# MLP second projection: new block schedule with four Winograd blocks, one block type whose low weight half is formed by an accumulating DMA, and a larger DMA scratch

A Trainium2 kernel in Tile, reviewed for correctness before it was run.

## The reference

~~~python
import math
import jax, jax.numpy as jnp
from jax import lax
import numpy as np
D_MODEL = 2048
BATCH = 1
SEQ = 256
DEPTH = 2
N_EVEN = (DEPTH + 1) // 2
N_ODD = DEPTH // 2
CONV_DIM = D_MODEL // 2
CONV_GROUPS = 16
CONV_WIDTH = 3
DIFF_HEADS = 8
DIFF_D = (D_MODEL // 2) // (2 * DIFF_HEADS)
DIFF_V = 2 * DIFF_D
DIFF_QK = DIFF_HEADS * 2 * DIFF_D
HYB_IN = 3 * CONV_DIM + 2 * DIFF_QK + DIFF_HEADS * DIFF_V
HYB_OUT = CONV_DIM + DIFF_HEADS * DIFF_V
FOX_HEADS = 16
FOX_D = D_MODEL // FOX_HEADS
FOX_IN = 3 * D_MODEL + FOX_HEADS
D_FF = 4 * D_MODEL
Q_BLOCK = 128
EPS = 1e-6
kernel_name = "hybrid_shortconv_diffattn_fox_sqrelu"
def _rmsnorm(x, g):
    xf = x.astype(jnp.float32)
    y = xf * lax.rsqrt(jnp.mean(xf * xf, axis=-1, keepdims=True) + EPS)
    return (y * g.astype(jnp.float32)).astype(x.dtype)
def _split(a, sizes):
    idx = [int(s) for s in np.cumsum(sizes)[:-1]]
    return jnp.split(a, idx, axis=-1)
def _causal_conv(u, w):
    c = u.shape[-1]
    return lax.conv_general_dilated(
        u, w[:, None, :].astype(u.dtype), window_strides=(1,),
        padding=[(CONV_WIDTH - 1, 0)], dimension_numbers=("NWC", "WIO", "NWC"),
        feature_group_count=c)
def _causal_mask(i, seq):
    q_pos = i * Q_BLOCK + jnp.arange(Q_BLOCK)
    k_pos = jnp.arange(seq)
    return k_pos[None, :] <= q_pos[:, None]
def _block_sweep(fn, seq):
    out = lax.map(fn, jnp.arange(seq // Q_BLOCK))
    nb, b, qb, h, e = out.shape
    return jnp.moveaxis(out, 0, 1).reshape(b, nb * qb, h, e)
def _diff_attention(q, k, v, lam, seq):
    scale = DIFF_D ** -0.5
    def block(i):
        qb = lax.dynamic_slice_in_dim(q, i * Q_BLOCK, Q_BLOCK, axis=1)
        s = jnp.einsum("bqhmd,bkhmd->bhmqk", qb, k,
                       preferred_element_type=jnp.float32) * scale
        s = jnp.where(_causal_mask(i, seq), s, -jnp.inf)
        p = jax.nn.softmax(s, axis=-1)
        pd = p[:, :, 0] - lam * p[:, :, 1]
        return jnp.einsum("bhqk,bkhe->bqhe", pd.astype(v.dtype), v)
    return _block_sweep(block, seq)
def _forgetting_attention(q, k, v, logf, seq):
    c = jnp.transpose(jnp.cumsum(logf, axis=1), (0, 2, 1))
    scale = FOX_D ** -0.5
    def block(i):
        qb = lax.dynamic_slice_in_dim(q, i * Q_BLOCK, Q_BLOCK, axis=1)
        c_q = lax.dynamic_slice_in_dim(c, i * Q_BLOCK, Q_BLOCK, axis=2)
        s = jnp.einsum("bqhd,bkhd->bhqk", qb, k,
                       preferred_element_type=jnp.float32) * scale
        s = s + (c_q[..., :, None] - c[..., None, :])
        s = jnp.where(_causal_mask(i, seq), s, -jnp.inf)
        p = jax.nn.softmax(s, axis=-1)
        return jnp.einsum("bhqk,bkhd->bqhd", p.astype(v.dtype), v)
    return _block_sweep(block, seq)
def _conv_diff_mixer(h, w_in, conv_w, dq_g, dk_g, lq1, lk1, lq2, lk2, subln_g, w_out, layer_idx):
    b, t, _ = h.shape
    proj = h @ w_in
    gate_b, gate_c, u, q, k, v = _split(
        proj, [CONV_DIM, CONV_DIM, CONV_DIM, DIFF_QK, DIFF_QK, DIFF_HEADS * DIFF_V])
    y_conv = gate_b * _causal_conv(gate_c * u, conv_w)
    q = _rmsnorm(q.reshape(b, t, DIFF_HEADS, 2, DIFF_D), dq_g)
    k = _rmsnorm(k.reshape(b, t, DIFF_HEADS, 2, DIFF_D), dk_g)
    v = v.reshape(b, t, DIFF_HEADS, DIFF_V)
    lam_init = 0.8 - 0.6 * math.exp(-0.3 * layer_idx)
    f32 = jnp.float32
    lam = (jnp.exp(jnp.sum(lq1.astype(f32) * lk1.astype(f32)))
           - jnp.exp(jnp.sum(lq2.astype(f32) * lk2.astype(f32))) + lam_init)
    o = _diff_attention(q, k, v, lam, t)
    o = _rmsnorm(o, subln_g) * (1.0 - lam_init)
    o = o.astype(h.dtype).reshape(b, t, DIFF_HEADS * DIFF_V)
    return jnp.concatenate([y_conv, o], axis=-1) @ w_out
def _fox_mixer(h, w_in, b_f, q_g, k_g, w_out):
    b, t, _ = h.shape
    proj = h @ w_in
    q, k, v, f = _split(proj, [D_MODEL, D_MODEL, D_MODEL, FOX_HEADS])
    q = _rmsnorm(q.reshape(b, t, FOX_HEADS, FOX_D), q_g)
    k = _rmsnorm(k.reshape(b, t, FOX_HEADS, FOX_D), k_g)
    v = v.reshape(b, t, FOX_HEADS, FOX_D)
    logf = jax.nn.log_sigmoid(f.astype(jnp.float32) + b_f.astype(jnp.float32))
    o = _forgetting_attention(q, k, v, logf, t)
    return o.reshape(b, t, D_MODEL) @ w_out
def _sqrelu_mlp(h, w1, w2):
    return jnp.square(jax.nn.relu(h @ w1)) @ w2
def setup_inputs(seed: int = 0) -> dict:
    key = jax.random.key(seed)
    ks = jax.random.split(key, 20)
    nrm = jax.random.normal
    f32 = jnp.float32
    D = D_MODEL
    return {
        "x": nrm(ks[0], (BATCH, SEQ, D), f32),
        "norm1_g": 1.0 + 0.02 * nrm(ks[1], (DEPTH, D), f32),
        "norm2_g": 1.0 + 0.02 * nrm(ks[2], (DEPTH, D), f32),
        "hyb_w_in": nrm(ks[3], (N_EVEN, D, HYB_IN), f32) * D ** -0.5,
        "hyb_conv_w": nrm(ks[4], (N_EVEN, CONV_WIDTH, CONV_DIM), f32) * CONV_WIDTH ** -0.5,
        "hyb_dq_g": 1.0 + 0.02 * nrm(ks[5], (N_EVEN, DIFF_D), f32),
        "hyb_dk_g": 1.0 + 0.02 * nrm(ks[6], (N_EVEN, DIFF_D), f32),
        "hyb_lq1": 0.1 * nrm(ks[7], (N_EVEN, DIFF_D), f32),
        "hyb_lk1": 0.1 * nrm(ks[8], (N_EVEN, DIFF_D), f32),
        "hyb_lq2": 0.1 * nrm(ks[9], (N_EVEN, DIFF_D), f32),
        "hyb_lk2": 0.1 * nrm(ks[10], (N_EVEN, DIFF_D), f32),
        "hyb_subln_g": 1.0 + 0.02 * nrm(ks[11], (N_EVEN, DIFF_V), f32),
        "hyb_w_out": nrm(ks[12], (N_EVEN, HYB_OUT, D), f32) * HYB_OUT ** -0.5,
        "fox_w_in": nrm(ks[13], (N_ODD, D, FOX_IN), f32) * D ** -0.5,
        "fox_b_f": 3.0 + 0.5 * nrm(ks[14], (N_ODD, FOX_HEADS), f32),
        "fox_q_g": 1.0 + 0.02 * nrm(ks[15], (N_ODD, FOX_D), f32),
        "fox_k_g": 1.0 + 0.02 * nrm(ks[16], (N_ODD, FOX_D), f32),
        "fox_w_out": nrm(ks[17], (N_ODD, D, D), f32) * D ** -0.5,
        "mlp_w1": nrm(ks[18], (DEPTH, D, D_FF), f32) * D ** -0.5,
        "mlp_w2": nrm(ks[19], (DEPTH, D_FF, D), f32) * D_FF ** -0.5,
    }
def reference(x, norm1_g, norm2_g, hyb_w_in, hyb_conv_w, hyb_dq_g, hyb_dk_g,
              hyb_lq1, hyb_lk1, hyb_lq2, hyb_lk2, hyb_subln_g, hyb_w_out,
              fox_w_in, fox_b_f, fox_q_g, fox_k_g, fox_w_out, mlp_w1, mlp_w2):
    for l in range(DEPTH):
        h = _rmsnorm(x, norm1_g[l])
        j = l // 2
        if l % 2 == 0:
            x = x + _conv_diff_mixer(h, hyb_w_in[j], hyb_conv_w[j], hyb_dq_g[j], hyb_dk_g[j],
                                     hyb_lq1[j], hyb_lk1[j], hyb_lq2[j], hyb_lk2[j],
                                     hyb_subln_g[j], hyb_w_out[j], l)
        else:
            x = x + _fox_mixer(h, fox_w_in[j], fox_b_f[j], fox_q_g[j], fox_k_g[j], fox_w_out[j])
        h = _rmsnorm(x, norm2_g[l])
        x = x + _sqrelu_mlp(h, mlp_w1[l], mlp_w2[l])
    return x
_drawn_inputs = setup_inputs
def setup_inputs(seed=0):
    import zlib
    import numpy as np
    out = dict(_drawn_inputs(seed))
    spreads = {}
    factors = {'norm2_g': 2.74,
     'hyb_dq_g': 5.763,
     'hyb_dk_g': 5.745,
     'hyb_lk1': 200.0,
     'hyb_lq2': 8.0,
     'hyb_lk2': 8.0,
     'hyb_subln_g': 5.418,
     'fox_q_g': 105.232,
     'fox_k_g': 105.605,
     'hyb_lq1': 64.0,
     'fox_b_f': 26.384}
    for name, (base, spread) in spreads.items():
        noise = np.random.default_rng([zlib.crc32(name.encode()), seed]).standard_normal(out[name].shape)
        drawn = base * np.exp(spread * noise) if base else spread * noise
        out[name] = __import__('jax').numpy.asarray(drawn.astype(out[name].dtype))
    for name, factor in factors.items():
        out[name] = (out[name] * factor).astype(out[name].dtype)
    return out
~~~

## The kernel before

This version passed the check below.

~~~python
import math
from contextlib import ExitStack
import concourse.bass as bass
import concourse.tile as tile
from concourse import mybir
from concourse._compat import with_exitstack
F32 = mybir.dt.float32
F32R = mybir.dt.float32r
AF = mybir.ActivationFunctionType
ALU = mybir.AluOpType
AX = mybir.AxisListType
PSUM = bass.MemoryType.PSUM
DRAM = bass.MemoryType.DRAM
P = 128
D = 2048
KT = D // P
CW = 512
NCH = D // CW
EPS = 1e-6
NEG = -1e30
@with_exitstack
def trunk_kernel(
    ctx: ExitStack,
    tc: tile.TileContext,
    x, norm1_g, norm2_g, hyb_w_in, hyb_conv_w, hyb_dq_g, hyb_dk_g,
    hyb_lq1, hyb_lk1, hyb_lq2, hyb_lk2, hyb_subln_g, hyb_w_out,
    fox_w_in, fox_b_f, fox_q_g, fox_k_g, fox_w_out, mlp_w1, mlp_w2, eye,
    out,
):
    nc = tc.nc
    const = ctx.enter_context(tc.tile_pool(name="const", bufs=1))
    resid = ctx.enter_context(tc.tile_pool(name="resid", bufs=1))
    actp = ctx.enter_context(tc.tile_pool(name="actp", bufs=9))
    wraw = ctx.enter_context(tc.tile_pool(name="wraw", bufs=3))
    wspl = ctx.enter_context(tc.tile_pool(name="wspl", bufs=3))
    qkv = ctx.enter_context(tc.tile_pool(name="qkv", bufs=2))
    work = ctx.enter_context(tc.tile_pool(name="work", bufs=2))
    small = ctx.enter_context(tc.tile_pool(name="small", bufs=2))
    dram = ctx.enter_context(tc.tile_pool(name="dram", bufs=1, space=DRAM))
    accp = ctx.enter_context(tc.tile_pool(name="accp", bufs=4, space=PSUM))
    tpp = ctx.enter_context(tc.tile_pool(name="tpp", bufs=4, space=PSUM))
    xall = resid.tile([P, NCH, 2, CW], F32, name="xr")
    xr = [xall[:, n] for n in range(NCH)]
    xv = x[0].rearrange("(t p) d -> p t d", p=P)
    ident = const.tile([P, P], F32, name="ident")
    nc.scalar.dma_start(ident, eye)
    grow = work.tile([P, 2 * P], F32, name="y")[:32, :P]
    nc.sync.dma_start(grow, norm1_g.rearrange("l (k p) -> (l k) p", p=P))
    for t in range(2):
        nc.sync.dma_start(xr[0][:, t, :], xv[:, t, 0:CW])
    nc.scalar.preload_act_table_set("natural_log_exp_and_others")
    g1 = const.tile([P, 32], F32, name="g1")
    ps = tpp.tile([P, CW], F32, name="tp")
    nc.tensor.transpose(ps[:, :32], grow, ident[:32, :32])
    nc.scalar.copy(g1, ps[:, :32])
    NROW = 61
    sv = const.tile([P, NROW], F32, name="sv")
    def gcol(which, l, kt):
        c = l * KT + kt
        return g1[:, c:c + 1] if which == 0 else sv[:, c:c + 1]
    pending = []
    late = []
    def flush():
        while late:
            late.pop(0)()
    def step():
        while pending:
            try:
                next(pending[0])
                return True
            except StopIteration:
                pending.pop(0)
        return False
    def until(done):
        while not done():
            assert step()
    def rsqrt(out_t, ss, inv_n, n):
        v = small.tile([P, n], F32, name=f"rv{n}")
        nc.vector.tensor_scalar(v, ss, inv_n, EPS, ALU.mult, ALU.add)
        y = small.tile([P, n], F32, name=f"ry{n}")
        nc.scalar.activation(y, v, AF.Ln)
        nc.scalar.activation(y, y, AF.Exp, scale=-0.5)
        t = small.tile([P, n], F32, name=f"rt{n}")
        nc.vector.tensor_tensor(t, y, y, ALU.mult)
        nc.vector.scalar_tensor_tensor(t, t, -0.5, v, ALU.mult, ALU.mult)
        nc.vector.scalar_tensor_tensor(out_t, t, 1.5, y, ALU.add, ALU.mult)
    class ActT:
        def __init__(self, row):
            self.row = row
            self.left = 4
            self.both = actp.tile([P, 4, 2, 2 * P], F32R, name="act")
            self.hi = self.both[:, :, 0, :]
            self.lo = self.both[:, :, 1, :]
        def split(self, sel, src, scalar, n):
            hi, lo = self.hi[sel], self.lo[sel]
            if scalar is None:
                nc.scalar.copy(hi, src)
                nc.vector.tensor_tensor(lo, src, hi.bitcast(F32), ALU.subtract)
            else:
                nc.scalar.activation(hi, src, AF.Copy, scale=scalar)
                nc.vector.scalar_tensor_tensor(lo, src, scalar, hi.bitcast(F32), ALU.mult, ALU.subtract)
            self.left -= n
    def split_w(src, shape=(4, CW), parts=1):
        n = src.shape[1]
        wh = wspl.tile([P, *shape], F32R, name="wh")[:, :n]
        wl = wspl.tile([P, *shape], F32R, name="wl")[:, :n]
        for i in range(parts):
            s = slice(i * n // parts, (i + 1) * n // parts)
            nc.scalar.copy(wh[:, s], src[:, s])
            nc.vector.tensor_tensor(wl[:, s], src[:, s], wh[:, s].bitcast(F32), ALU.subtract)
        return wh, wl
    def gemm(acts, w, c0, first=False):
        acc = []
        total = 4 * len(acts)
        i = 0
        for ai, a in enumerate(acts):
            raw = wraw.tile([P, 4, CW], F32, name="raw")
            src = w[a.row:a.row + CW, c0:c0 + CW].rearrange("(k p) n -> p k n", p=P)
            if first and ai == 0:
                for h in range(2):
                    nc.sync.dma_start(raw[:, 2 * h:2 * h + 2, :], src[:, 2 * h:2 * h + 2, :])
            else:
                nc.sync.dma_start(raw, src)
            wh, wl = split_w(raw, parts=2 if first else 1)
            if i == 0:
                flush()
                acc += [accp.tile([P, CW], F32, name="acc") for _ in range(2)]
            until(lambda: a.left <= 0)
            for h in range(2):
                for t in range(2):
                    ts = slice(t * P, (t + 1) * P)
                    for k in (2 * h, 2 * h + 1):
                        st, sp = i + k == 0, i + k == total - 1
                        nc.tensor.matmul(acc[t], a.hi[:, k, ts], wh[:, k, :], start=st, stop=False)
                        nc.tensor.matmul(acc[t], a.hi[:, k, ts], wl[:, k, :], start=False, stop=False)
                        nc.tensor.matmul(acc[t], a.lo[:, k, ts], wh[:, k, :], start=False, stop=sp)
                step()
            i += 4
        return acc
    class Norm:
        def __init__(self, which, l):
            self.which, self.l = which, l
            self.ss = small.tile([P, 2, NCH], F32, name="nss", bufs=3)
            self.acts = [ActT(n * CW) for n in range(NCH)]
            self.rstd = None
        def chunk(self, n):
            a = self.acts[n]
            for j in range(4):
                ps = tpp.tile([P, CW], F32, name="tp")
                for t in range(2):
                    nc.tensor.transpose(ps[:, t * P:(t + 1) * P], xr[n][:, t, j * P:(j + 1) * P], ident)
                a.split((slice(None), j), ps[:, :2 * P], gcol(self.which, self.l, 4 * n + j), 1)
                if j == 1:
                    yield
            for t in range(2):
                junk = work.tile([P, CW], F32, name="junk")
                nc.scalar.activation(junk, xr[n][:, t, :], AF.Square, accum_out=self.ss[:, t, n:n + 1])
            if n == NCH - 1:
                s = small.tile([P, 2], F32, name="nsum")
                nc.vector.tensor_reduce(s, self.ss, AX.X, ALU.add)
                self.rstd = small.tile([P, 2], F32, name="rstd", bufs=3)
                rsqrt(self.rstd, s, 1.0 / D, 2)
            yield
        def finish(self):
            until(lambda: self.rstd is not None)
        def r(self, t):
            self.finish()
            return self.rstd[:, t:t + 1]
    qk_tile = []
    def proj(nm, w, c0, name, first=False):
        acc = gemm(nm.acts, w, c0, first)
        if name == "q":
            qk_tile.append(qkv.tile([P, 4, CW], F32, name="qk"))
        o = qkv.tile([P, 2, CW], F32, name="v") if name == "v" else \
            qk_tile[-1][:, (0 if name == "q" else 2):(2 if name == "q" else 4), :]
        for t in range(2):
            nc.scalar.activation(o[:, t, :], acc[t], AF.Copy, scale=nm.r(t))
        return o
    lam_init = 0.8 - 0.6 * math.exp(-0.3 * 0)
    gains = const.tile([P, 3], F32, name="gains")
    mask = const.tile([P, 3 * P], F32, name="mask")
    ones = const.tile([P, P], F32, name="ones")
    triu = const.tile([P, P], F32, name="triu")
    nlam = const.tile([P, 1], F32, name="nlam")
    bfb = const.tile([P, 16], F32, name="bfb")
    GP = 16 * 32 + 96
    gw = const.tile([P, KT, 16], F32, name="gw")
    gws = const.tile([P, GP], F32R, name="gws")
    def setup():
        rows = work.tile([P, 2 * P], F32, name="y")[:, :P]
        lv = work.tile([P, 12 * P], F32, name="ob", bufs=1)[:, :2 * P].rearrange("p (v d) -> p v d", v=4)
        nc.scalar.dma_start(rows[0:32], norm2_g.rearrange("l (k p) -> (l k) p", p=P))
        nc.scalar.dma_start(rows[32:56], hyb_conv_w[0].rearrange("w (k p) -> (w k) p", p=P))
        for c in range(0, P, 64):
            nc.scalar.dma_start(rows[56:57, c:c + 64], hyb_dq_g)
            nc.scalar.dma_start(rows[57:58, c:c + 64], hyb_dk_g)
        nc.scalar.dma_start(rows[58:59], hyb_subln_g)
        nc.scalar.dma_start(rows[59:60], fox_q_g)
        nc.scalar.dma_start(rows[60:61], fox_k_g)
        for i, v in enumerate((hyb_lq1, hyb_lk1, hyb_lq2, hyb_lk2)):
            nc.scalar.dma_start(lv[:, i, :], v.broadcast_to([P, 64]))
        nc.scalar.dma_start(bfb, fox_b_f.broadcast_to([P, 16]))
        nc.scalar.dma_start(gw, fox_w_in[0, :, 3 * D:3 * D + 16].rearrange("(k p) n -> p k n", p=P))
        nc.gpsimd.memset(mask, 0.0)
        for b in (0, 2):
            nc.gpsimd.affine_select(
                out=mask[:, b * P:(b + 1) * P], in_=mask[:, b * P:(b + 1) * P], pattern=[[-1, P]],
                compare_op=ALU.is_ge, fill=NEG, base=0, channel_multiplier=1)
        nc.gpsimd.memset(ones, 1.0)
        nc.gpsimd.affine_select(
            out=triu, in_=ones, pattern=[[1, P]], compare_op=ALU.is_ge, fill=0.0, base=0,
            channel_multiplier=-1)
        yield
        yield
        ps = tpp.tile([P, CW], F32, name="tp")
        nc.tensor.transpose(ps[:, :NROW], rows[:NROW, :], ident[:NROW, :NROW])
        nc.vector.tensor_copy(sv, ps[:, :NROW])
        nc.vector.scalar_tensor_tensor(gains[:, 0:1], sv[:, 56:57], 64.0 ** -0.5, sv[:, 57:58], ALU.mult, ALU.mult)
        nc.vector.scalar_tensor_tensor(gains[:, 1:2], sv[:, 59:60], 128.0 ** -0.5, sv[:, 60:61], ALU.mult, ALU.mult)
        nc.vector.tensor_scalar(gains[:, 2:3], sv[:, 58:59], 1.0 - lam_init, None, ALU.mult)
        yield
        lp = work.tile([P, 2, P], F32, name="y")[:, :, :64]
        nc.vector.tensor_tensor(lp, lv[:, 0::2, :], lv[:, 1::2, :], ALU.mult)
        ls = small.tile([P, 2], F32, name="ls", bufs=1)
        nc.vector.tensor_reduce(ls, lp, AX.X, ALU.add)
        nc.scalar.activation(ls, ls, AF.Exp)
        nc.vector.tensor_tensor(nlam, ls[:, 1:2], ls[:, 0:1], ALU.subtract)
        nc.vector.tensor_scalar(nlam, nlam, -lam_init, None, ALU.add)
        yield
    def head_norm(tiles, hd):
        g = CW // hd
        m = len(tiles) * 2 * g
        ss = small.tile([P, m], F32, name=f"hss{m}")
        for i, q in enumerate(tiles):
            for t in range(2):
                sq = work.tile([P, CW], F32, name="junk")
                nc.scalar.activation(sq, q[:, t, :], AF.Square)
                nc.vector.tensor_reduce(
                    ss[:, (2 * i + t) * g:(2 * i + t + 1) * g],
                    sq.rearrange("p (h d) -> p h d", d=hd), AX.X, ALU.add)
            yield
        rs = small.tile([P, m], F32, name=f"hrs{m}")
        rsqrt(rs, ss, 1.0 / hd, m)
        for i, q in enumerate(tiles):
            for t in range(2):
                v = q[:, t, :].rearrange("p (h d) -> p h d", d=hd)
                s = rs[:, (2 * i + t) * g:(2 * i + t + 1) * g]
                nc.vector.tensor_tensor(v, v, s.unsqueeze(2).broadcast_to([P, g, hd]), ALU.mult)
        yield
    def qk_transposed(q, k, h, gain):
        ps = tpp.tile([P, CW], F32, name="tp")
        hs = slice(h * P, (h + 1) * P)
        for i, s in enumerate((q, k)):
            for t in range(2):
                o = (2 * i + t) * P
                nc.tensor.transpose(ps[:, o:o + P], s[:, t, hs], ident)
        qk = work.tile([P, 2, 2 * P], F32, name="qkT")
        nc.scalar.activation(qk[:, 0, :], ps[:, :2 * P], AF.Copy, scale=gain)
        nc.vector.tensor_copy(qk[:, 1, :], ps[:, 2 * P:])
        return qk
    SEG = (slice(0, P), slice(P, 3 * P))
    def prob_transposed(p):
        ps = tpp.tile([P, CW], F32, name="tp")
        for b in range(3):
            nc.tensor.transpose(ps[:, b * P:(b + 1) * P], p[:, b * P:(b + 1) * P], ident)
        pT = work.tile([P, 3 * P], F32, name="pT")
        nc.scalar.copy(pT, ps[:, :3 * P])
        return pT
    STAGES = [("T", 0), ("S", 0), ("T", 1), ("S", 1), ("P", 0), ("T", 2), ("A", 0), ("S", 2),
              ("P", 1), ("T", 3), ("A", 1), ("S", 3), ("P", 2), ("A", 2), ("P", 3), ("A", 3)]
    def diff_attention(q, k, v, a):
        yield from head_norm((q, k), 64)
        o = work.tile([P, 12 * P], F32, name="ob", bufs=1)[:, :2 * CW].rearrange("p (t d) -> p t d", t=2)
        qk, pr, pT = {}, {}, {}
        for stage, h in STAGES:
            hs = slice(h * P, (h + 1) * P)
            if stage == "T":
                qk[h] = qk_transposed(q, k, h, gains[:, 0:1])
            elif stage == "S":
                s = work.tile([P, 2, 3 * P], F32, name="s")
                for m in range(2):
                    ms = slice(64 * m, 64 * m + 64)
                    ps = tpp.tile([P, CW], F32, name="tp")
                    nc.tensor.matmul(ps[:, 0:P], qk[h][ms, 0, 0:P], qk[h][ms, 1, 0:P], start=True, stop=True)
                    nc.tensor.matmul(
                        ps[:, P:3 * P], qk[h][ms, 0, P:2 * P], qk[h][ms, 1, :], start=True, stop=True)
                    nc.vector.tensor_tensor(s[:, m, :], ps[:, :3 * P], mask, ALU.add)
                mx = small.tile([P, 2, 2], F32, name="mx")
                rs = small.tile([P, 2, 2], F32, name="rs")
                for t in range(2):
                    nc.vector.tensor_reduce(mx[:, t, :], s[:, :, SEG[t]], AX.X, ALU.max, negate=True)
                for t in range(2):
                    for m in range(2):
                        nc.scalar.activation(
                            s[:, m, SEG[t]], s[:, m, SEG[t]], AF.Exp, bias=mx[:, t, m:m + 1],
                            accum_out=rs[:, t, m:m + 1])
                ri = small.tile([P, 2, 2], F32, name="ri")
                nc.vector.reciprocal(ri, rs)
                nc.vector.tensor_scalar(ri[:, :, 1], ri[:, :, 1], nlam, None, ALU.mult)
                for t in range(2):
                    nc.vector.tensor_scalar(s[:, 1, SEG[t]], s[:, 1, SEG[t]], ri[:, t, 1:2], None, ALU.mult)
                    nc.vector.scalar_tensor_tensor(
                        s[:, 0, SEG[t]], s[:, 0, SEG[t]], ri[:, t, 0:1], s[:, 1, SEG[t]], ALU.mult, ALU.add)
                pr[h] = s[:, 0, :]
            elif stage == "P":
                pT[h] = prob_transposed(pr[h])
            else:
                po = tpp.tile([P, CW], F32, name="tp")
                nc.tensor.matmul(po[:, 0:P], pT[h][:, 0:P], v[:, 0, hs], start=True, stop=True)
                nc.tensor.matmul(po[:, P:2 * P], pT[h][:, P:2 * P], v[:, 0, hs], start=True, stop=False)
                nc.tensor.matmul(po[:, P:2 * P], pT[h][:, 2 * P:3 * P], v[:, 1, hs], start=False, stop=True)
                nc.scalar.copy(o[:, :, hs], po[:, :2 * P].rearrange("p (t d) -> p t d", t=2))
            yield
        yield from head_norm((o,), P)
        for h in range(0, 4, 2):
            ps = tpp.tile([P, CW], F32, name="tp")
            for j in range(2):
                for t in range(2):
                    c = (2 * j + t) * P
                    nc.tensor.transpose(ps[:, c:c + P], o[:, t, (h + j) * P:(h + j + 1) * P], ident)
            a.split((slice(None), slice(h, h + 2)), ps.rearrange("p (k t) -> p k t", k=2), gains[:, 2:3], 2)
            yield
    def conv_mixer(c, u, b, half, a):
        for t in range(2):
            nc.vector.tensor_tensor(c[:, t, :], c[:, t, :], u[:, t, :], ALU.mult)
        yield
        for j in range(4):
            js = slice(j * P, (j + 1) * P)
            ps = tpp.tile([P, CW], F32, name="tp")
            for i, s in enumerate((c, b)):
                for t in range(2):
                    o = (2 * i + t) * P
                    nc.tensor.transpose(ps[:, o:o + P], s[:, t, js], ident)
            z = work.tile([P, 2 * P + 2], F32, name="z")
            nc.vector.memset(z[:, 0:2], 0.0)
            nc.scalar.copy(z[:, 2:], ps[:, :2 * P])
            def wcol(w):
                i = 32 + w * 8 + half * 4 + j
                return sv[:, i:i + 1]
            y = work.tile([P, 2 * P], F32, name="y")
            nc.vector.tensor_scalar(y, z[:, 0:2 * P], wcol(0), None, ALU.mult)
            nc.vector.scalar_tensor_tensor(y, z[:, 1:2 * P + 1], wcol(1), y, ALU.mult, ALU.add)
            nc.vector.scalar_tensor_tensor(y, z[:, 2:2 * P + 2], wcol(2), y, ALU.mult, ALU.add)
            nc.vector.tensor_tensor(y, ps[:, 2 * P:], y, ALU.mult)
            a.split((slice(None), j), y, None, 1)
            yield
    fc = const.tile([P, 2, 16], F32, name="fc")
    fcd = dram.tile([16, 2 * P], F32, name="fcd")
    def forget_gates(nm):
        wv = gws[:, :KT * 32].rearrange("p (k n) -> p k n", n=32)
        nc.scalar.copy(gws[:, KT * 32:], ones[:, :96])
        nc.scalar.copy(wv[:, :, 0:16], gw)
        nc.vector.tensor_tensor(wv[:, :, 16:32], gw, wv[:, :, 0:16].bitcast(F32), ALU.subtract)
        yield
        acc = tpp.tile([P, CW], F32, name="tp")
        for kt in range(KT):
            a = nm.acts[kt // 4]
            lw = gws[:, kt * 32:kt * 32 + P]
            nc.tensor.matmul(acc[:, :2 * P], lw, a.hi[:, kt % 4, :], start=kt == 0, stop=False)
            nc.tensor.matmul(acc[:, :2 * P], lw, a.lo[:, kt % 4, :], start=False, stop=kt == KT - 1)
            if kt % 8 == 7:
                yield
        ft = work.tile([P, 2 * P], F32, name="y")[:32, :]
        nc.vector.tensor_copy(ft, acc[:32, :2 * P])
        yield
        ps = tpp.tile([P, CW], F32, name="tp")
        for t in range(2):
            nc.tensor.transpose(ps[:, t * 32:(t + 1) * 32], ft[:, t * P:(t + 1) * P], ident[:32, :32])
        f = small.tile([P, 2, 32], F32, name="ff", bufs=1)
        nc.vector.tensor_copy(f, ps[:, :64].rearrange("p (t h) -> p t h", t=2))
        nm.finish()
        z = small.tile([P, 2, 16], F32, name="fz", bufs=1)
        nc.vector.tensor_tensor(z, f[:, :, 0:16], f[:, :, 16:32], ALU.add)
        for t in range(2):
            nc.vector.scalar_tensor_tensor(z[:, t, :], z[:, t, :], nm.r(t), bfb, ALU.mult, ALU.add)
        e = small.tile([P, 2, 16], F32, name="fe", bufs=1)
        u = small.tile([P, 2, 16], F32, name="fu", bufs=1)
        d = small.tile([P, 2, 16], F32, name="fd", bufs=1)
        nc.vector.tensor_scalar(e, z, -1.0, None, ALU.mult)
        nc.vector.tensor_tensor(e, e, z, ALU.min)
        nc.scalar.activation(e, e, AF.Exp)
        nc.vector.tensor_scalar(u, e, 1.0, None, ALU.add)
        nc.vector.scalar_tensor_tensor(d, u, -1.0, e, ALU.add, ALU.subtract)
        r = small.tile([P, 2, 16], F32, name="fr", bufs=1)
        nc.vector.reciprocal(r, u)
        nc.vector.tensor_tensor(d, d, r, ALU.mult)
        nc.scalar.activation(u, u, AF.Ln)
        nc.vector.tensor_tensor(u, u, d, ALU.subtract)
        lf = small.tile([P, 2, 16], F32, name="flf", bufs=1)
        nc.vector.scalar_tensor_tensor(lf, z, 0.0, u, ALU.min, ALU.subtract)
        yield
        yield
        yield
        ps = tpp.tile([P, CW], F32, name="tp")
        nc.tensor.matmul(ps[:, 0:16], triu, lf[:, 0, :], start=True, stop=True)
        nc.tensor.matmul(ps[:, 16:32], ones, lf[:, 0, :], start=True, stop=False)
        nc.tensor.matmul(ps[:, 16:32], triu, lf[:, 1, :], start=False, stop=True)
        nc.vector.tensor_copy(fc, ps[:, :32].rearrange("p (t h) -> p t h", t=2))
        yield
        ps = tpp.tile([P, CW], F32, name="tp")
        for t in range(2):
            nc.tensor.transpose(ps[:16, t * P:(t + 1) * P], fc[:, t, :], ident)
        ct = work.tile([P, 2 * P], F32, name="y")[:16, :]
        nc.vector.tensor_scalar(ct, ps[:16, :2 * P], -1.0, None, ALU.mult)
        nc.scalar.dma_start(fcd, ct)
        yield
    def fox_attention(q, k, v, g, a):
        bias = work.tile([P, 12 * P], F32, name="ob", bufs=1).rearrange("p (h b t) -> p h b t", h=4, b=3)
        src = fcd[4 * g:4 * g + 4, :].unsqueeze(0)
        nc.scalar.dma_start(bias[:, :, 0, :], src[:, :, 0:P].broadcast_to([P, 4, P]))
        nc.scalar.dma_start(
            bias[:, :, 1:3, :].rearrange("p h b t -> p h (b t)"), src.broadcast_to([P, 4, 2 * P]))
        tri = mask[:, 0:P].unsqueeze(1).broadcast_to([P, 4, P])
        for b in (0, 2):
            nc.gpsimd.tensor_tensor(bias[:, :, b, :], bias[:, :, b, :], tri, ALU.add)
        bv = bias.rearrange("p h b t -> p h (b t)")
        yield from head_norm((q, k), P)
        qk, pr, pT = {}, {}, {}
        for stage, h in STAGES:
            hs = slice(h * P, (h + 1) * P)
            if stage == "T":
                qk[h] = qk_transposed(q, k, h, gains[:, 1:2])
            elif stage == "S":
                ps = tpp.tile([P, CW], F32, name="tp")
                nc.tensor.matmul(ps[:, 0:P], qk[h][:, 0, 0:P], qk[h][:, 1, 0:P], start=True, stop=True)
                nc.tensor.matmul(ps[:, P:3 * P], qk[h][:, 0, P:2 * P], qk[h][:, 1, :], start=True, stop=True)
                s = work.tile([P, 2, 3 * P], F32, name="s")[:, 0, :]
                mx = small.tile([P, 2], F32, name="fmx")
                rs = small.tile([P, 2], F32, name="frs")
                for t in range(2):
                    nc.vector.scalar_tensor_tensor(
                        s[:, SEG[t]], bv[:, h, SEG[t]], fc[:, t, 4 * g + h:4 * g + h + 1], ps[:, SEG[t]],
                        ALU.add, ALU.add)
                    nc.vector.tensor_reduce(mx[:, t:t + 1], s[:, SEG[t]], AX.X, ALU.max, negate=True)
                    nc.scalar.activation(
                        s[:, SEG[t]], s[:, SEG[t]], AF.Exp, bias=mx[:, t:t + 1], accum_out=rs[:, t:t + 1])
                ri = small.tile([P, 2], F32, name="fri")
                nc.vector.reciprocal(ri, rs)
                for t in range(2):
                    nc.vector.tensor_scalar(s[:, SEG[t]], s[:, SEG[t]], ri[:, t:t + 1], None, ALU.mult)
                pr[h] = s
            elif stage == "P":
                pT[h] = prob_transposed(pr[h])
            else:
                po = tpp.tile([P, CW], F32, name="tp")
                nc.tensor.matmul(po[:, 0:2 * P], v[:, 0, hs], pT[h][:, 0:2 * P], start=True, stop=False)
                nc.tensor.matmul(po[:, P:2 * P], v[:, 1, hs], pT[h][:, 2 * P:3 * P], start=False, stop=True)
                a.split((slice(None), h), po[:, :2 * P], None, 1)
            yield
    def out_proj(acts, w, nxt):
        for part in (acts[:-1], acts[-1:]):
            for n in range(NCH):
                acc = gemm(part, w, n * CW)
                for t in range(2):
                    nc.vector.tensor_tensor(xr[n][:, t, :], acc[t], xr[n][:, t, :], ALU.add)
                if len(part) == 1:
                    pending.append(nxt.chunk(n))
    def gemm_t(acts, w, c0):
        acc = []
        for c in range(2):
            raw = wraw.tile([P, 8, 2 * P], F32, name="raw")
            r0 = c * 8 * P
            nc.sync.dma_start(raw, w[r0:r0 + 8 * P, c0:c0 + 2 * P].rearrange("(k p) n -> p k n", p=P))
            wh, wl = split_w(raw, (8, 2 * P))
            if c == 0:
                flush()
                acc += [accp.tile([P, CW], F32, name="acc") for _ in range(2)]
            for h in range(2):
                a = acts[2 * c + h]
                until(lambda: a.left <= 0)
                for f in range(2):
                    fs = slice(f * P, (f + 1) * P)
                    for k in range(4):
                        st = c + h + k == 0
                        nc.tensor.matmul(
                            acc[f], wh[:, 4 * h + k, fs], a.both[:, k, :, :].rearrange("p s t -> p (s t)"), start=st, stop=False)
                    for k in range(4):
                        sp = (c, h, k) == (1, 1, 3)
                        nc.tensor.matmul(acc[f][:, 2 * P:], wl[:, 4 * h + k, fs], a.hi[:, k, :], start=False, stop=sp)
                step()
        return acc
    KINDS = "SCSCSCCC"
    class PairS:
        def __init__(self):
            self.t = actp.tile([P, 8, 2, P], F32R, name="act")
        def fill(self, f):
            nc.vector.tensor_tensor(f[:, 4:6], f[:, 0:2], f[:, 1:4:2], ALU.subtract)
            nc.vector.tensor_tensor(f[:, 6], f[:, 5], f[:, 0], ALU.subtract)
            nc.vector.tensor_tensor(f[:, 7], f[:, 2], f[:, 6], ALU.add)
            nc.scalar.copy(self.t[:, :, 0, :], f)
            nc.vector.tensor_tensor(self.t[:, :, 1, :], f, self.t[:, :, 0, :].bitcast(F32), ALU.subtract)
        def part(self, i):
            return self.t[:, i, 0, :], self.t[:, i, 1, :]
    class PairC:
        def __init__(self, t):
            self.t = t
        def fill(self, f):
            f = f[:, :4].rearrange("p (k t) n -> p k (t n)", k=2)
            nc.scalar.copy(self.t[:, :, 0, :], f)
            nc.vector.tensor_tensor(self.t[:, :, 1, :], f, self.t[:, :, 0, :].bitcast(F32), ALU.subtract)
        def part(self, k, t):
            ts = slice(t * P, (t + 1) * P)
            return self.t[:, k, 0, ts], self.t[:, k, 1, ts]
    def hidden(nm, w, c0):
        pairs, half = [], None
        for i, kind in enumerate(KINDS):
            acc = gemm_t(nm.acts, w, c0 + 2 * i * P)
            if kind == "S":
                p = PairS()
            elif half is not None:
                p, half = PairC(half), None
            elif "C" in KINDS[i + 1:]:
                t = actp.tile([P, 4, 2, 2 * P], F32R, name="act")
                p, half = PairC(t[:, :2]), t[:, 2:]
            else:
                p = PairC(qkv.tile([P, 2, 2, 2 * P], F32R, name="v"))
            pairs.append(p)
            def take(acc=acc, p=p):
                f = qkv.tile([P, 4, CW], F32, name="qk")[:, :2].rearrange("p a (f n) -> p (a f) n", n=P)
                for j in range(2):
                    fj = f[:, 2 * j:2 * j + 2].rearrange("p t n -> p (t n)")
                    nc.scalar.copy(fj, acc[j][:, 2 * P:])
                    nc.vector.tensor_tensor(fj, acc[j][:, :2 * P], fj, ALU.add)
                f4 = f[:, :4].rearrange("p t n -> p (t n)")
                nc.vector.scalar_tensor_tensor(f4, f4, 0.0, f4, ALU.max, ALU.mult)
                p.fill(f)
            late.append(take)
        return pairs
    def products(acc, a, b, started, last):
        nc.tensor.matmul(acc, a[0], b[0], start=not started, stop=False)
        nc.tensor.matmul(acc, a[0], b[1], start=False, stop=False)
        nc.tensor.matmul(acc, a[1], b[0], start=False, stop=last)
    def gemm_pair(pairs, w, r0, n, r2, done):
        B = {}
        live = set()
        for i, (kind, p) in enumerate(zip(KINDS, pairs)):
            raw = wraw.tile([P, 4, CW], F32, name="raw")
            nc.sync.dma_start(
                raw.rearrange("p (k h) n -> p k (h n)", k=2),
                w[r0 + 2 * i * P:r0 + 2 * (i + 1) * P, n * CW:(n + 2) * CW].rearrange("(k p) n -> p k n", p=P))
            more = KINDS[i + 1:]
            if kind == "S":
                T = qkv.tile([P, 4, CW], F32, name="qk")
                nc.vector.tensor_tensor(
                    T[:, 0:2], raw[:, 1:3], raw[:, 0:1].broadcast_to([P, 2, CW]), ALU.add)
                nc.vector.tensor_tensor(T[:, 2], T[:, 1], raw[:, 1], ALU.add)
                nc.vector.tensor_tensor(T[:, 3], T[:, 2], raw[:, 3], ALU.add)
                wa, wb = split_w(raw[:, 1:4]), split_w(T)
            else:
                wa = split_w(raw)
            if i == 0:
                flush()
                for nm in ("P2", "Q3", "Q4", "X"):
                    B[nm] = accp.tile([P, CW], F32, name="acc")
                for nm in ("P1", "Q5", "P7", "P6"):
                    B[nm] = tpp.tile([P, CW], F32, name="tp")
            def mul(bank, a, ws, j, last):
                products(B[bank], a, (ws[0][:, j, :], ws[1][:, j, :]), bank in live, last)
                live.add(bank)
            if kind == "S":
                for bank, f, ws, j in (
                        ("P1", 0, wa, 0), ("P2", 2, wa, 2), ("Q3", 7, wa, 1),
                        ("Q5", 5, wb, 0), ("P7", 4, wb, 1), ("P6", 6, wb, 2), ("Q4", 3, wb, 3)):
                    mul(bank, p.part(f), ws, j, "S" not in more and bank in ("P1", "Q5", "P7", "P6"))
            else:
                for k in range(2):
                    for bank, t, h in (("P2", 0, 1), ("Q3", 0, 0), ("X", 1, 0), ("Q4", 1, 1)):
                        mul(bank, p.part(k, t), wa, 2 * k + h, not more and k == 1)
            if i == KINDS.rindex("S") + 1:
                E = qkv.tile([P, 4, CW], F32, name="qk")
                nc.scalar.copy(E[:, 3], B["P1"])
                nc.vector.tensor_tensor(E[:, 2], B["P6"], E[:, 3], ALU.add)
                nc.vector.tensor_tensor(E[:, 1], B["P7"], E[:, 2], ALU.add)
                nc.vector.tensor_tensor(
                    E[:, 0:3:2], B["Q5"].unsqueeze(1).broadcast_to([P, 2, CW]), E[:, 1:3], ALU.subtract)
                for t in (1, 0):
                    x2 = xall[:, n:n + 2, t, :]
                    e = E[:, 2 - 2 * t:4 - 2 * t]
                    nc.vector.scalar_tensor_tensor(x2, e, r2[:, t:t + 1], x2, ALU.mult, ALU.add)
                done(0)
            step()
        def final():
            for bank, m, t in (("P2", n + 1, 0), ("Q3", n, 0), ("X", n, 1), ("Q4", n + 1, 1)):
                nc.vector.scalar_tensor_tensor(
                    xr[m][:, t, :], B[bank], r2[:, t:t + 1], xr[m][:, t, :], ALU.mult, ALU.add)
                done(1, m, t)
        late.append(final)
    def mlp(nm, l, nxt):
        ov = out[0].rearrange("(t p) d -> p t d", p=P)
        r2 = None
        for g in range(4):
            pairs = hidden(nm, mlp_w1[l], g * D)
            if g == 0:
                r2 = small.tile([P, 2], F32, name="r2", bufs=3)
                for t in range(2):
                    nc.vector.tensor_tensor(r2[:, t:t + 1], nm.r(t), nm.r(t), ALU.mult)
            for n in (0, 2):
                def done(stage, m=None, t=None, n=n, g=g):
                    if g != 3:
                        return
                    if nxt is None:
                        if stage == 1:
                            q = nc.sync if t == 0 else nc.scalar
                            q.dma_start(ov[:, t, m * CW:(m + 1) * CW], xr[m][:, t, :])
                    elif n == 2 and stage == 0:
                        pending.extend([nxt.chunk(0), nxt.chunk(1)])
                    elif n == 2 and (m, t) == (n + 1, 1):
                        pending.extend([nxt.chunk(2), nxt.chunk(3)])
                gemm_pair(pairs, mlp_w2[l], g * D, n, r2, done)
        if nxt is None:
            flush()
    def load_x(n):
        if n > 0:
            nc.sync.dma_start(xr[n], xv[:, :, n * CW:(n + 1) * CW])
        yield from nm.chunk(n)
    nm = Norm(0, 0)
    pending += [load_x(n) for n in range(NCH)] + [setup()]
    w = hyb_w_in[0]
    C = 1024
    acts = []
    for g in range(2):
        q = proj(nm, w, 3 * C + g * CW, "q", first=g == 0)
        k = proj(nm, w, 4 * C + g * CW, "k")
        v = proj(nm, w, 5 * C + g * CW, "v")
        acts.append(ActT(C + g * CW))
        pending.append(diff_attention(q, k, v, acts[-1]))
    for g in range(2):
        c = proj(nm, w, C + g * CW, "q")
        u = proj(nm, w, 2 * C + g * CW, "k")
        b = proj(nm, w, g * CW, "v")
        acts.append(ActT(g * CW))
        pending.append(conv_mixer(c, u, b, g, acts[-1]))
    nm2 = Norm(1, 0)
    out_proj(acts, hyb_w_out[0], nm2)
    nm = Norm(0, 1)
    mlp(nm2, 0, nm)
    w = fox_w_in[0]
    acts = []
    for g in range(4):
        q = proj(nm, w, g * CW, "q")
        if g == 0:
            pending.append(forget_gates(nm))
        k = proj(nm, w, D + g * CW, "k")
        v = proj(nm, w, 2 * D + g * CW, "v")
        acts.append(ActT(g * CW))
        pending.append(fox_attention(q, k, v, g, acts[-1]))
    nm2 = Norm(1, 1)
    out_proj(acts, fox_w_out[0], nm2)
    mlp(nm2, 1, None)
_INS = ["x", "norm1_g", "norm2_g", "hyb_w_in", "hyb_conv_w", "hyb_dq_g", "hyb_dk_g",
        "hyb_lq1", "hyb_lk1", "hyb_lq2", "hyb_lk2", "hyb_subln_g", "hyb_w_out",
        "fox_w_in", "fox_b_f", "fox_q_g", "fox_k_g", "fox_w_out", "mlp_w1", "mlp_w2"]
_OUTS = [((1, 256, 2048), "float32")]
def kernel(**inputs):
    import numpy as _np
    import concourse.bacc as _bacc
    import concourse.tile as _tile
    from concourse import mybir as _mybir
    from concourse.bass_utils import run_bass_kernel_spmd as _run
    nc = _bacc.Bacc("TRN2", target_bir_lowering=False, num_devices=1, dynamic_dma_scratch_size=1024)
    arrays, args = {}, []
    for name in _INS:
        a = _np.ascontiguousarray(inputs[name])
        arrays[f"in_{name}_dram"] = a
        args.append(nc.dram_tensor(f"in_{name}_dram", a.shape, _mybir.dt.from_np(a.dtype), kind="ExternalInput").ap())
    arrays["eye_dram"] = _np.eye(P, dtype=_np.float32)
    args.append(nc.dram_tensor("eye_dram", (P, P), _mybir.dt.float32, kind="ExternalInput").ap())
    for i, (shape, dtype) in enumerate(_OUTS):
        dt = _mybir.dt.from_np(_np.dtype(dtype))
        args.append(nc.dram_tensor(f"out_{i}_dram", shape, dt, kind="ExternalOutput").ap())
    with _tile.TileContext(nc) as tc:
        trunk_kernel(tc, *args)
    r = _run(nc, [arrays], core_ids=[0])
    got = tuple(r.results[0][f"out_{i}_dram"] for i in range(len(_OUTS)))
    return got[0]
~~~

## The change

The MLP's second GEMM processes 256-row weight blocks, either as seven-product Winograd blocks ("S") or as plain blocks ("C"). The change raises the S count from three to four, saving PE work. It adds a type "D" that takes the hi/lo weight split off VectorE: ScalarE writes the negated rounded weight into `wl`, and a GpSimd-issued accumulating DMA adds the raw weight from DRAM. The D block is loaded one block ahead to hide that chain, and the DMA scratch is doubled to hold the descriptors.

~~~diff
--- before.py
+++ after.py
@@ -478,9 +478,9 @@
                         sp = (c, h, k) == (1, 1, 3)
                         nc.tensor.matmul(acc[f][:, 2 * P:], wl[:, 4 * h + k, fs], a.hi[:, k, :], start=False, stop=sp)
                 step()
         return acc
-    KINDS = "SCSCSCCC"
+    KINDS = "SCSDSCSC"
     class PairS:
         def __init__(self):
             self.t = actp.tile([P, 8, 2, P], F32R, name="act")
         def fill(self, f):
@@ -508,9 +508,9 @@
             if kind == "S":
                 p = PairS()
             elif half is not None:
                 p, half = PairC(half), None
-            elif "C" in KINDS[i + 1:]:
+            elif set("CD") & set(KINDS[i + 1:]):
                 t = actp.tile([P, 4, 2, 2 * P], F32R, name="act")
                 p, half = PairC(t[:, :2]), t[:, 2:]
             else:
                 p = PairC(qkv.tile([P, 2, 2, 2 * P], F32R, name="v"))
@@ -532,21 +532,36 @@
         nc.tensor.matmul(acc, a[1], b[0], start=False, stop=last)
     def gemm_pair(pairs, w, r0, n, r2, done):
         B = {}
         live = set()
+        def load(i):
+            raw = wraw.tile([P, 4, CW], F32, name="raw")
+            src = w[r0 + 2 * i * P:r0 + 2 * (i + 1) * P, n * CW:(n + 2) * CW].rearrange("(k p) n -> p k n", p=P)
+            nc.sync.dma_start(raw.rearrange("p (k h) n -> p k (h n)", k=2), src)
+            if KINDS[i] != "D":
+                return raw, None
+            wl = wspl.tile([P, 4, CW], F32R, name="wl")
+            nc.scalar.activation(wl, raw, AF.Copy, scale=-1.0)
+            for k in range(2):
+                nc.gpsimd.dma_start(
+                    wl.rearrange("p (k h) n -> p k (h n)", k=2)[:, k], src[:, k], accum_op=ALU.add)
+            return raw, wl
+        ahead = {}
         for i, (kind, p) in enumerate(zip(KINDS, pairs)):
-            raw = wraw.tile([P, 4, CW], F32, name="raw")
-            nc.sync.dma_start(
-                raw.rearrange("p (k h) n -> p k (h n)", k=2),
-                w[r0 + 2 * i * P:r0 + 2 * (i + 1) * P, n * CW:(n + 2) * CW].rearrange("(k p) n -> p k n", p=P))
+            raw, wl = ahead.pop(i, None) or load(i)
+            if KINDS[i + 1:i + 2] == "D":
+                ahead[i + 1] = load(i + 1)
             more = KINDS[i + 1:]
             if kind == "S":
                 T = qkv.tile([P, 4, CW], F32, name="qk")
                 nc.vector.tensor_tensor(
                     T[:, 0:2], raw[:, 1:3], raw[:, 0:1].broadcast_to([P, 2, CW]), ALU.add)
                 nc.vector.tensor_tensor(T[:, 2], T[:, 1], raw[:, 1], ALU.add)
                 nc.vector.tensor_tensor(T[:, 3], T[:, 2], raw[:, 3], ALU.add)
                 wa, wb = split_w(raw[:, 1:4]), split_w(T)
+            elif kind == "D":
+                wa = wspl.tile([P, 4, CW], F32R, name="wh"), wl
+                nc.scalar.copy(wa[0], raw)
             else:
                 wa = split_w(raw)
             if i == 0:
                 flush()
@@ -561,8 +576,15 @@
                 for bank, f, ws, j in (
                         ("P1", 0, wa, 0), ("P2", 2, wa, 2), ("Q3", 7, wa, 1),
                         ("Q5", 5, wb, 0), ("P7", 4, wb, 1), ("P6", 6, wb, 2), ("Q4", 3, wb, 3)):
                     mul(bank, p.part(f), ws, j, "S" not in more and bank in ("P1", "Q5", "P7", "P6"))
+            elif kind == "D":
+                for q in (0, 2, 1):
+                    for k in range(2):
+                        for bank, t, h in (("P2", 0, 1), ("Q3", 0, 0), ("X", 1, 0), ("Q4", 1, 1)):
+                            nc.tensor.matmul(
+                                B[bank], p.part(k, t)[q // 2], wa[q % 2][:, 2 * k + h, :], start=bank not in live, stop=False)
+                            live.add(bank)
             else:
                 for k in range(2):
                     for bank, t, h in (("P2", 0, 1), ("Q3", 0, 0), ("X", 1, 0), ("Q4", 1, 1)):
                         mul(bank, p.part(k, t), wa, 2 * k + h, not more and k == 1)
@@ -656,9 +678,9 @@
     import concourse.bacc as _bacc
     import concourse.tile as _tile
     from concourse import mybir as _mybir
     from concourse.bass_utils import run_bass_kernel_spmd as _run
-    nc = _bacc.Bacc("TRN2", target_bir_lowering=False, num_devices=1, dynamic_dma_scratch_size=1024)
+    nc = _bacc.Bacc("TRN2", target_bir_lowering=False, num_devices=1, dynamic_dma_scratch_size=2048)
     arrays, args = {}, []
     for name in _INS:
         a = _np.ascontiguousarray(inputs[name])
         arrays[f"in_{name}_dram"] = a
~~~

## The check

The check is the build for the chip, then a run in the instruction-level simulator with its race detector on. The run must end, and the outputs must be finite and agree with the reference within bounds. The ways it can end:

A. it passes
B. a data race: two accesses to the same memory (SBUF, PSUM or DRAM) that nothing orders, a PSUM bank conflict among them
C. a semaphore race: a wait that different increments can meet, or an increment or clear that is not ordered with a wait and can change what the wait sees
D. deadlock or hang: instructions wait on each other for ever, whether the build finds the cycle, the simulator stops, or the run times out
E. NaN or inf turns up in an output or on the way
F. wrong values: finite, but they differ from the reference by more than the check allows
G. a read of memory that was never written or still holds another tile's data, or an access out of bounds
H. the build refuses the kernel: no space, an operand or instruction that the hardware rules do not allow, or a check of the builder such as low-precision accumulation
I. the chip stops the program with an error

## The review, before the run

**SBUF capacity (least trusted).** Bytes per partition, with each slot padded to 32 bytes:

- `const`: 7168
- `resid`: 16384
- `actp`: 9 × 8192 = 73728
- `wraw`: 3 × 8192 = 24576
- `wspl`: 2 tags × 3 × 8192 = 49152
- `qkv`: 2 × 8192 + 2 × 4096 = 24576
- `work`: 27712 (`y` 2048, `junk` 4096, `ob` 6144, `qkT` 4096, `s` 6144, `pT` 3072, `z` 2112)
- `small`: about 4224

The sum is 227520. The Trainium skill's SBUF page gives 224 KiB active per partition (229376) and takes the DMA-descriptor scratch out of it.

With `dynamic_dma_scratch_size=1024`, 228352 remain and the old kernel fits with 832 to spare. With `dynamic_dma_scratch_size=2048`, 227328 remain, which is 192 short. No pool was reduced. The `v` tag no longer holds a PairC, but `proj` still sizes it at 4096. The margin is thin: without the padding of small tiles, about 700 bytes come back and everything fits.

**Slots of tag `act` (9).**

- `nm.acts` holds 4 slots and is read by `gemm_t` in every `g`, so it stays live until the last `hidden`.
- Under the old `KINDS`, S took 3 slots, four Cs shared 2, and the last C went to `qkv` `v`. That is 4 + 5 = 9, exactly full.
- Under `"SCSDSCSC"`, S takes 4. Blocks 1 and 3 share one slot, and blocks 5 and 7 share one. That is 4 + 6 = 10.

The tenth tile is the PairS of block 6, first written in its `fill`.

Reordering cannot rescue it. An earlier pair tile is freed only after `gemm_pair` with n=2. That call needs the four `accp` slots held by n=0's `P2`, `Q3`, `Q4` and `X`. Those are freed by `final`, after block 6's products, which need block 6's `fill`. This is a closed cycle at g=0 of the first MLP. If the pools fit, the scheduler must report a deadlock at build.

**Which comes first.** Both faults belong to the build. Pool space has to be placed before any tile in `work` or `small` can be written, and both are used in the first layer's norm. The slot cycle appears only in the MLP. If the space count holds, it is the first failure.

**Accumulating DMA.** It is issued from GpSimd, as the skill's DMA page requires for accumulation and casts. The source is F32 and the destination F32R. Whether the builder accepts accumulation with that dtype pair is a smaller doubt. Each half is 128 rows of 1024 contiguous elements, under the 2048-element limit. The two halves write disjoint columns. The order from ScalarE's write to the accumulate, and on to the matmul, follows from tile dependencies on `wl`.

**Weight slots.** At block 2 with lookahead, `wl` is first written for D, then for `wa` and `wb` of S: three tiles in three slots. `wh` uses two there, and D's own `wh` at block 3 is the third. Two `raw` tiles are live out of three. No cycle here.

**Numerics.** `wl` is −round(w) + w, the same residual VectorE produced. D issues hi·hi, hi·lo and lo·hi: `q` in (0, 2, 1) selects `p.part[q // 2]` and `wa[q % 2]`, giving (0,0), (1,0), (0,1). All three products are present.

**PSUM flags.** D starts a bank only when `bank not in live`. `X` is already started by block 1. Block 6 stops `P1`, `Q5`, `P7` and `P6`. Block 7 stops `P2`, `Q3`, `X` and `Q4`. `KINDS.rindex("S") + 1` is 7, a valid trip, so the `E` combination still runs, after block 6's products.

**Pending work.** `done(0)` now fires on the last trip, so fewer `step()` calls remain there. The consumers' `until` loops drain the rest.

**Races and semaphores.** There are no manual waits, and Tile orders every access. Nothing here reads unwritten memory.

Chances: A 3%, B 1%, C 0%, D 42%, E 0%, F 1%, G 1%, H 51%, I 1%.

Forecast: H.

## The result

The version was refused by the build.

~~~text
ValueError: Not enough space for pool "small" with 4.125 kb per partition, max_allocated=0 in MemoryType.SB. There was 3.78125 kb per partition left
  Pool allocated at kernel.py:38
  line 694, in kernel: trunk_kernel(tc, *args)
~~~

## The repair

A later version passed the same check. Against the failing version:

~~~diff
--- before.py
+++ after.py
@@ -184,8 +184,6 @@
     nlam = const.tile([P, 1], F32, name="nlam")
     bfb = const.tile([P, 16], F32, name="bfb")
     GP = 16 * 32 + 96
-    gw = const.tile([P, KT, 16], F32, name="gw")
-    gws = const.tile([P, GP], F32R, name="gws")
     def setup():
         rows = work.tile([P, 2 * P], F32, name="y")[:, :P]
         lv = work.tile([P, 12 * P], F32, name="ob", bufs=1)[:, :2 * P].rearrange("p (v d) -> p v d", v=4)
@@ -200,7 +198,6 @@
         for i, v in enumerate((hyb_lq1, hyb_lk1, hyb_lq2, hyb_lk2)):
             nc.scalar.dma_start(lv[:, i, :], v.broadcast_to([P, 64]))
         nc.scalar.dma_start(bfb, fox_b_f.broadcast_to([P, 16]))
-        nc.scalar.dma_start(gw, fox_w_in[0, :, 3 * D:3 * D + 16].rearrange("(k p) n -> p k n", p=P))
         nc.gpsimd.memset(mask, 0.0)
         for b in (0, 2):
             nc.gpsimd.affine_select(
@@ -347,6 +344,11 @@
     fc = const.tile([P, 2, 16], F32, name="fc")
     fcd = dram.tile([16, 2 * P], F32, name="fcd")
     def forget_gates(nm):
+        gt = actp.tile([P, 16 * P], F32R, name="act")
+        gws = gt[:, :GP]
+        gw = work.tile([P, 2 * P], F32, name="y").rearrange("p (k n) -> p k n", n=16)
+        nc.scalar.dma_start(gw, fox_w_in[0, :, 3 * D:3 * D + 16].rearrange("(k p) n -> p k n", p=P))
+        yield
         wv = gws[:, :KT * 32].rearrange("p (k n) -> p k n", n=32)
         nc.scalar.copy(gws[:, KT * 32:], ones[:, :96])
         nc.scalar.copy(wv[:, :, 0:16], gw)
@@ -509,7 +511,7 @@
                 p = PairS()
             elif half is not None:
                 p, half = PairC(half), None
-            elif set("CD") & set(KINDS[i + 1:]):
+            elif i < 3:
                 t = actp.tile([P, 4, 2, 2 * P], F32R, name="act")
                 p, half = PairC(t[:, :2]), t[:, 2:]
             else:
@@ -679,7 +681,7 @@
     import concourse.tile as _tile
     from concourse import mybir as _mybir
     from concourse.bass_utils import run_bass_kernel_spmd as _run
-    nc = _bacc.Bacc("TRN2", target_bir_lowering=False, num_devices=1, dynamic_dma_scratch_size=2048)
+    nc = _bacc.Bacc("TRN2", target_bir_lowering=False, num_devices=1, dynamic_dma_scratch_size=4096)
     arrays, args = {}, []
     for name in _INS:
         a = _np.ascontiguousarray(inputs[name])
~~~

## Which parts matter

Each of these was run through the same check:

- the repair without its part at lines 682 to 682 (from `nc = _bacc.Bacc("TRN2", target_bir_lowering=False, num_devices=1, dyna`) of the failing version: passed the check
- the repair without its part at lines 512 to 512 (from `elif set("CD") & set(KINDS[i + 1:]):`) of the failing version: deadlocked ("DeadlockException: Deadlock detected! / Tile act_3599 (needed by I-3615, InstTensorCopy from kernel.py::492) is waiting for a slot of tag 'act' (without tag= or offset=, a tile's tag is its name) of pool 'actp' (bufs=9); all of that tag's slots are held by act_2300, act_2301, act_2302, act_2303, act_3069, act_3159, act_3246, act_3422, act_3512. / Tile wh_3983 (needed by I-3985, InstTensorCopy from kernel.py::109) is waiting for a slot of tag 'wh' (without tag= or offset=, a tile's tag is its name) of pool 'wspl' (bufs=3); all of that tag's slots are held")
- only the part of the repair at lines 203 to 203 (from `nc.scalar.dma_start(gw, fox_w_in[0, :, 3 * D:3 * D + 16].rearrange("(k`) of the failing version: was refused by the build, as before
- only the part of the repair at lines 350 to 350 (from `wv = gws[:, :KT * 32].rearrange("p (k n) -> p k n", n=32)`) of the failing version: was refused by the build, as before
- only the part of the repair at lines 512 to 512 (from `elif set("CD") & set(KINDS[i + 1:]):`) of the failing version: was refused by the build, as before
- only the part of the repair at lines 682 to 682 (from `nc = _bacc.Bacc("TRN2", target_bir_lowering=False, num_devices=1, dyna`) of the failing version: was refused by the build, as before

## Why

**The fault.** The build stops while placing pool `small`, the last SBUF pool declared. It needs 4.125 kb per partition, which is 4224 bytes, and 3.78125 kb, or 3872 bytes, are left. The shortage is 352 bytes.

The change adds no tag, enlarges no tile and raises no `bufs`. `load` reuses `raw` in `wraw` and `wl` in `wspl` at their old shapes. What takes space is `dynamic_dma_scratch_size=2048` in place of 1024. If the parameter counts bytes per partition, the old build had 3872 + 1024 = 4896 bytes left and fitted with 672 to spare. Another 1024 bytes of scratch overdraw that by 352. The one-for-one reading is inferred. The tool shows only that the same pools fitted before and no longer do.

By count, the pools placed before `small` take 223296 bytes: `const` 7168, `resid` 16384, `actp` 73728, `wraw` 24576, `wspl` 49152, `qkv` 24576, `work` 27712. Out of 229376 − 2048 = 227328, that leaves 4032, not 3872. The evidence does not explain the other 160 bytes.

**What removes it.** The repair drops `gw = const.tile([P, KT, 16], F32, name="gw")` and `gws = const.tile([P, GP], F32R, name="gws")`. These held 1024 + 2432 = 3456 bytes for the whole kernel, although only `forget_gates` reads them (`setup` merely loads `gw`). They now sit in a rotating `act` slot and a `y` slot that already exist, so no pool grows. This cures the shortage: about 3104 bytes are spare at scratch 2048. The deletion needs its companions, the removed DMA in `setup` and the new head of `forget_gates`. Either companion alone was refused, because the `const` tiles were still declared. The deletion alone was not run, and would leave names undefined.

**What does not.** Raising the scratch to 4096 is not needed: the repair without it passed, and that part alone was refused. It spends part of the freed space.

**A second fault behind the first.** The line `elif set("CD") & set(KINDS[i + 1:]):` has no part in the space error; changing it alone was refused as before. The repair without it deadlocked, so the failing version held this fault too.

In code order the holders of tag `act` come first: four consecutive tiles, act_2300 to act_2303, which fit the norm's activations. Then come act_3069, act_3159, act_3246, act_3422 and act_3512. In one call of `hidden`, new `act` tiles are made at blocks 0, 1, 2, 4, 5 and 6, since blocks 3 and 7 take leftover halves. The five holders fit blocks 0, 1, 2, 4 and 5, and the waiter act_3599 fits block 6. It needs a tenth slot of nine. Line 492 of that version is `nc.scalar.copy` in `PairS.fill`, two lines below its place in the failing version.

The waiter waits for slots whose last readers come later in code. The pair tiles are read up to `gemm_pair` with n=2, which in turn cannot get past the n=0 call while block 6 is unfilled. `elif i < 3:` sends blocks 5 and 7 to the two `v` slots, so 4 + 5 = 9 slots suffice.

The smallest repair that was run is the whole repair without the scratch line. Keeping scratch at 1024 with the new `KINDS` was not run.

## On a chip

The refusal comes at build, so nothing reaches a chip, but the limit is physical: the Trainium skill's SBUF page gives 224 KiB active per partition on trn2, less the DMA-descriptor scratch. The slot deadlock behind it was also reported by the builder. Whether 1024 or 2048 bytes of scratch would be enough for the accumulating DMAs on a chip is shown by nothing here.

## The review in hindsight

The forecast was right. What decided it was adding up every pool with padded slots and subtracting the enlarged scratch: "With `dynamic_dma_scratch_size=2048`, 227328 remain, which is 192 short." Its 4224 bytes for `small` match the tool's 4.125 kb exactly. It also placed the two faults in the right order: pool space first, the slot cycle of tag `act` later. The run of the repair without line 512 deadlocked with all nine slots of that tag held.

Two flaws remain. The shortage was 352 bytes, so its count missed 160 bytes that nothing here explains. The hedge "without the padding of small tiles, about 700 bytes come back and everything fits" reopened a point its own count had closed, and 42% was left on D. The old version is a cross-check: by the same padded count it fitted with 832 bytes to spare, less than the 1024 bytes the change adds.

## What to carry to other kernels

When a change enlarges a reserve outside the pools, such as DMA scratch, add up every SBUF pool per partition with padded slots and compare the old margin with the growth. When a block schedule changes, recount the tiles of each tag that are live together against `bufs`; a space error at build can hide a slot deadlock. Constants used in a single phase are good candidates to move into rotating slots that already exist, as the passing repair did.
